# A change to a kernel

A Trainium2 kernel in raw Bass. Each change is traced through the code before it is run; then its result is given, and at the end why.

## The inputs

From the reference program:

~~~python
D_MODEL = 1024
BATCH = 1
SEQ = 256
DEPTH = 1
D_MIX = D_MODEL
D_POOL = D_MIX // 2
D_ATTN = D_MIX - D_POOL
POOL_WINDOWS = (2, 4, 8, 16)
N_POOL_GROUPS = len(POOL_WINDOWS)
POOL_GROUP_DIM = D_POOL // N_POOL_GROUPS
HEAD_DIM = 64
N_HEADS = D_ATTN // HEAD_DIM
DILATION_PAIRS = ((128, 1), (512, 4), (2048, 16))
Q_BLOCK = 128
D_PROJ_IN = D_POOL + 3 * D_ATTN
D_FF = 2816
N_MOD = 9
EPS = 1e-6
DEPTH_2 = 2
N_MIXERS = 2
N_HEADS_2 = D_MODEL // HEAD_DIM
MIX_WIDTH = N_HEADS_2 * HEAD_DIM
N_KV_A = max(1, N_HEADS_2 // 8)
N_KV_B = max(1, N_HEADS_2 // 4)
WINDOW = 128
MOBA_BLOCK = 256
MOBA_TOPK = 3
MOBA_Q_CHUNK = 16
ROPE_THETA = 10000.0
NORM_EPS = 1e-5
NEG = -1e30
N_LAYERS_A = (DEPTH_2 + 1) // 2
N_LAYERS_B = DEPTH_2 // 2
IN_A = 2 * MIX_WIDTH + 2 * N_KV_A * HEAD_DIM
IN_B = 2 * MIX_WIDTH + 2 * N_KV_B * HEAD_DIM
_drawn_inputs = setup_inputs
def setup_inputs(seed=0):
    out = dict(first_inputs(seed))
    for name, value in second_inputs(seed + 1).items():
        if name != "x":
            out[name + "_2"] = value
    return out
def setup_inputs(seed=0):
    import zlib
    import numpy as np
    out = dict(_drawn_inputs(seed))
    spreads = {}
    factors = {'b_ada': 2.69,
     'g_ffn1': 7.367,
     'g_mix': 4.872,
     'pool_scale': 5.284,
     'g_ffn2': 7.279,
     'norm_g_2': 8.0,
     'sinks_a_2': 5.317,
     'final_g_2': 2.943}
    for name, (base, spread) in spreads.items():
        noise = np.random.default_rng([zlib.crc32(name.encode()), seed]).standard_normal(out[name].shape)
        drawn = base * np.exp(spread * noise) if base else spread * noise
        out[name] = jnp.asarray(drawn.astype(out[name].dtype))
    for name, factor in factors.items():
        out[name] = (out[name] * factor).astype(out[name].dtype)
    return out
~~~

## The kernel

This version passes the check below. Parts that the changes do not touch are left out, as marked.

~~~python
from contextlib import ExitStack
import numpy as np
import concourse.bass as bass
from concourse import mybir
F32 = mybir.dt.float32
F32R = mybir.dt.float32r
ALU = mybir.AluOpType
ACT = mybir.ActivationFunctionType
AX_X = mybir.AxisListType.X
P = 128
S = 256
D = 1024
DC = D // P
F = 2816
UC = 256
UNIT = DC * UC
FB = F // UC
NS = 3
HD = 64
NEG = -1e30
EPS1, EPS2 = 1e-6, 1e-5
SCALE = HD ** -0.5
MOD_UNITS = 9 * D // UC
MOD_START = 2 * D // UC
SW = 384
C_IDENT, C_ROT, C_DIST, C_MULT, C_WIN, C_CAUSAL = 0, 128, 256, 640, 1024, 1408
C_COS, C_SIN, C_COUNT, C_END = 1792, 2048, 2304, 2368
def shape_constants():
    out = np.zeros((P, C_END), np.float32)
    out[:, C_IDENT:C_IDENT + P] = np.eye(P)
    for m in range(P):
        if m % HD < HD // 2:
            out[m + HD // 2, C_ROT + m] = -1.0
        else:
            out[m - HD // 2, C_ROT + m] = 1.0
    q = np.arange(P)[:, None]
    d = np.concatenate([q - np.arange(P)[None], P + q - np.arange(S)[None]], axis=1)
    out[:, C_DIST:C_DIST + SW] = np.maximum(d, 0)
    times = (d <= 128).astype(int) + (d % 4 == 0) + (d % 16 == 0)
    times = np.where(d >= 0, times, 0)
    out[:, C_MULT:C_MULT + SW] = np.where(times > 0, np.log(np.maximum(times, 1)), NEG)
    out[:, C_WIN:C_WIN + SW] = np.where((d >= 0) & (d < 128), 0.0, NEG)
    out[:, C_CAUSAL:C_CAUSAL + SW] = np.where(d >= 0, 0.0, NEG)
    inv = np.float32(10000.0) ** (-np.arange(0, HD, 2, dtype=np.float32) / np.float32(HD))
    ang = np.arange(S, dtype=np.float32)[None] * inv.astype(np.float32)[np.arange(P) % (HD // 2)][:, None]
    out[:, C_COS:C_COS + S] = np.cos(ang)
    out[:, C_SIN:C_SIN + S] = np.sin(ang)
    for g in range(4):
        w = 2 ** (g + 1)
        out[:, C_COUNT + 16 * g:C_COUNT + 16 * (g + 1)] = w / np.minimum(np.arange(16) + 1, w)
    return out
MIX_NORM = {"pool": 1, "window": 4, "causal": 5}
def mixer_plan():
    u, p, r, h, g, y, z = 3 * FB, 0, 0, 0, 0, 0, 0
    mods = MOD_START
    plans = {}
    for name in ("pool", "window", "causal"):
        steps = []
# ... lines 59 to 65 stand in the diff
            order += ["ROTK", "ROTQ", "Z0", "SC0"]
            for i in range(1, 4):
                order += [f"Q{i}", f"TPV{i - 1}", "ROTQ", f"Z{i}", f"SC{i}"]
            order += ["OUTA", "TPV3", "OUTB", "OUT1", "OUT2", "OUT3"]
        for what in order:
            kind, i = what.rstrip("0123456789"), what.lstrip("ABCDEFGHIJKLMNOPQRSTUVWXYZ")
            i = int(i) if i else 0
            st = dict(kind=kind, i=i, mixer=name)
            if kind in ("U", "K", "V", "KV", "Q", "Z", "W"):
                st.update(job=True, p=p, first=p == first_job)
                if kind == "Q":
                    q = p
                p += 1
                st["zs"] = z if kind == "Z" and i else 0
                z += kind == "Z"
                if kind == "W":
                    st["y"] = y
                    y += 1
                else:
                    st["u"] = u
                    u += 1
            elif kind in ("ROTK", "ROTQ"):
                st.update(r=r, p=p - 1 if kind == "ROTQ" else first_job)
                r += 1
            elif kind == "SC":
                st.update(h=h, local=h - first_head, rots=r, mods=mods, q=q)
                h += 4
            elif kind == "MOD":
                st["h"] = h
                mods = 22
            elif kind == "TPV":
                st.update(h=first_head + 4 * i, g=g, y=y, local=4 * i)
                g += 2
                y += 2
            elif kind in ("OUTA", "OUTB", "OUT"):
                st["u"] = u
                st["first_y"] = first_y
                if kind != "OUTA":
                    u += 1
            st["jobs"] = p
            st["zs_all"] = z
            steps.append(st)
        for st, after in zip(steps, steps[1:]):
            st["next"] = after
        if name == "pool":
            u += 3 * FB
        plans[name] = steps
    assert u == 3 * FB + 12 + 3 * FB + 13 + 14
    return plans, u
PLANS, UNITS = mixer_plan()
BY_ROWS = range(20, 32)
ADA_SLOT = {a: 1 if 9 <= a < 20 else a % 2 for a in range(MOD_START, MOD_UNITS)}
ADA_SLOT.update({a: (0, 2, 1)[(a - 20) % 3] for a in BY_ROWS})
def macc_slot(a):
    return a % 2 if a in BY_ROWS else ADA_SLOT[a]
def ada_landings(a):
    return 16 * sum(ADA_SLOT[n] == ADA_SLOT[a] for n in range(MOD_START, a + 1))
def products(a):
    return sum(n not in BY_ROWS for n in range(MOD_START, a + 1))
def slot_before(a):
    return max([n for n in range(MOD_START, a) if ADA_SLOT[n] == ADA_SLOT[a]], default=-1)
START_ORDER = (4, 0, 5, 1, 6, 2, 7, 3)
# ... lines 128 to 130 left out
def build(nc, x, c, w_ada, b_ada, g_ffn1, w1_gate, w1_up, w1_down, g_mix, w_in, w_pool, pool_scale, w_out,
          g_ffn2, w2_gate, w2_up, w2_down, g_final, norm_g_2, w_in_a_2, sinks_a_2, w_in_b_2, w_out_2,
          final_g_2, shape_consts, out):
    with ExitStack() as ctx:
# ... lines 135 to 138 left out
        raw = sb("raw", [P, NS, UNIT])
        whi = sb("whi", [P, NS, UNIT], F32R)
        wlo = sb("wlo", [P, NS, UNIT], F32R)
# ... lines 142 to 178 left out
        tiny = sb("tiny", [P, 4])
        junk = sb("junk", [P, 8])
# ... lines 181 to 215 left out
        landed = [sem(f"landed{s}") for s in range(NS)]
# ... lines 217 to 290 left out
        first_col = {"pool": dict(U=0, Q=512, K=1024, V=1536), "window": dict(Q=0, KV=1024, Z=1280),
                     "causal": dict(Q=0, K=1024, V=1280, Z=1536)}
# ... lines 293 to 295 left out
        def norm_shift(k, m):
            return mod[:, 24 * k + m:24 * k + m + 1] if k < 3 else tiny[:, 2:3]
# ... lines 298 to 302 left out
        def _(sp):
            def load_unit(u, view, add=0, reps=None):
                if u >= NS or reps is not None:
                    sp.wait_ge(lo_done, u - NS + 1 + (3 * reps if reps is not None else 0))
                sp.dma_start(raw[:, u % NS, :].rearrange("p (c n) -> p c n", c=view.shape[1]),
                             view).then_inc(landed[u % NS], 16)
            def load_ada(a, reps=None):
# ... lines 310 to 313 left out
                elif last >= 0:
                    sp.wait_ge(macc_done, last + 1 + (reps if reps is not None else 0))
                elif ADA_SLOT[a] == 2:
# ... lines 317 to 331 left out
            for f in range(2):
                base = FFN_UNIT[f]
                gate, up, down = ffn_w[f]
                if f == 1:
                    load_unit(base, gate[:, :, 0:UC])
# ... lines 337 to 340 left out
                if first:
                    sp.wait_ge(row_done, 6)
                    load_unit(2, gate[:, :, UC:2 * UC])
# ... lines 344 to 348 left out
                for start, end in ((1, 4), (4, FB - 1)) if first else ((0, 4), (4, FB - 1)):
                    with sp.Fori(start, end) as j:
                        u = base + 2
                        load_unit(u, gate[:, :, bass.ds(j * UC + UC, UC)], reps=j)
# ... lines 353 to 360 left out
                    elif end == 4:
# ... lines 362 to 368 left out
                for name in ("pool",) if first else ("window", "causal"):
                    for st in PLANS[name]:
                        if "u" not in st or st["kind"] == "OUTA":
                            continue
                        n = st["i"] if st["kind"] != "OUTB" else 0
                        if st["kind"] in ("OUTB", "OUT"):
# ... lines 375 to 390 left out
        def _(pool):
# ... lines 392 to 409 left out
            nc.gpsimd.memset(cpad[:, :, :], 0.0).then_inc(set_done, 1)
            pool.wait_ge(c_done, 1)
            product(8)
            product(9)
            with pool.Fori(0, FB - 1) as j:
                product(10, reps=j)
            def bias(h):
                if h >= 2:
                    pool.wait_ge(sm_read, h - 1)
                slope = 2.0 ** (-8.0 * (h + 1) / 8)
                link(nc.gpsimd.tensor_scalar(alibi[:, h % 2], consts[:, C_DIST:C_DIST + SW], -slope, None, ALU.mult))
                nc.gpsimd.tensor_tensor(alibi[:, h % 2], alibi[:, h % 2], consts[:, C_MULT:C_MULT + SW],
                                        ALU.add).then_inc(alibi_done, 1)
            def pooling(g):
                src = tmp[:, g]
                own = tmp[:, g, 8:8 + S]
                for i in range(g + 1):
                    to = pw[:, i % 2]
                    link(nc.gpsimd.tensor_tensor(to[:, 8:8 + S], src[:, 8:8 + S], src[:, 8 - 2 ** i:8 - 2 ** i + S],
                                                 ALU.add))
                    src = to
                win = src[:, 8:8 + S]
                link(nc.gpsimd.tensor_scalar(win, win, 1.0 / 2 ** (g + 1), None, ALU.mult))
                link(nc.gpsimd.tensor_tensor(win[:, 0:16], win[:, 0:16],
                                             consts[:, C_COUNT + 16 * g:C_COUNT + 16 * (g + 1)], ALU.mult))
                ins = nc.gpsimd.tensor_tensor(own, win, own, ALU.subtract)
                ins.then_inc(pooled, 1)
                pool.wait_ge(pooled, g + 1)
            add_squares(1)
            pool.wait_ge(tables_in, 16)
            bias(0)
            bias(1)
            pool.wait_ge(hlo_done, FB)
            link(nc.gpsimd.memset(tmp[:, :, 0:8], 0.0))
            for st in PLANS["pool"]:
                if st["kind"] == "U":
                    pool.wait_ge(job_out, st["p"] + 1)
                    pooling(2 * st["i"])
                    pooling(2 * st["i"] + 1)
                elif st["kind"] == "SC":
                    for h in range(max(2, 4 * st["i"]), 4 * st["i"] + 4):
                        bias(h)
            add_squares(2)
            for a in range(32, MOD_UNITS):
                product(a)
            for k in range(3, 6):
                add_squares(k)
        @block.scalar
        def _(act):
            def high(u, reps=None, by=None):
                if u >= UNITS:
                    return
                n = 16 * (u // NS + 1)
                act.wait_ge(landed[u % NS], n + 16 * reps if reps is not None else n)
                nc.scalar.activation(whi[:, u % NS], raw[:, u % NS], ACT.Copy).then_inc(hi_done, 1)
            def squares(k, chunks=range(DC)):
                for m in chunks:
                    act.wait_ge(res_done, DC * k + m + 1)
                    if m >= 4:
                        if k == 0:
                            act.wait_ge(ss_done, m - 3)
# ... lines 471 to 476 stand in the diff
                act.wait_ge(ss_done, DC + 5 * k)
                eps = tiny[:, 0:1] if k <= 3 else tiny[:, 1:2]
                nc.scalar.activation(std[:, :], ss_ps, ACT.Sqrt, bias=eps, scale=1.0 / D).then_inc(std_done, 1)
            def norm_high(k, chunks=range(DC)):
                for m in chunks:
                    act.wait_ge(t_done, DC * tnum[k] + m + 1)
                    nc.scalar.activation(nhi[:, m], tn[:, m % 4], ACT.Identity,
                                         bias=norm_shift(k, m)).then_inc(nhi_done, 1)
            def job(st):
                act.wait_ge(job_done, st["p"] + 1)
                bank = acc[st["p"] % 2]
                pair = bank[:, :].rearrange("p (b n) -> p b n", b=2)
                kind, i, mixer = st["kind"], st["i"], st["mixer"]
                if kind == "U":
                    ins = nc.scalar.activation(tmp[:, 2 * i:2 * i + 2, 8:8 + S], pair, ACT.Copy)
                elif kind == "K":
                    to = kd[:, 2 * i:2 * i + 2] if mixer == "pool" else kraw[:, :, :]
                    ins = nc.scalar.activation(to, pair, ACT.Copy)
                elif kind == "V":
                    ins = nc.scalar.activation(vv[:, :, UC * i:UC * (i + 1)], pair, ACT.Copy)
                elif kind == "KV":
                    nc.scalar.activation(kraw[:, 0], bank[:, 0:S], ACT.Copy)
                    ins = nc.scalar.activation(vv[:, :, 0:P], bank[:, S:2 * S].rearrange("p (b n) -> p b n", b=2),
                                               ACT.Copy)
                elif kind == "Q":
                    ins = nc.scalar.activation(qT[:, :, :] if mixer == "pool" else qraw[:, :, :], pair, ACT.Copy,
                                               scale=SCALE)
                elif kind == "Z":
                    if i:
                        act.wait_ge(og_done, z_pairs[mixer] + 2 * i)
                    ins = nc.scalar.activation(sz[:, :, :], pair, ACT.Tanh, scale=0.5)
                else:
                    if i:
                        act.wait_ge(ylo_done, st["y"])
                    for n in range(2):
# ... lines 512 to 518 stand in the diff
                    nc.scalar.activation(yhi[:, 2 * i:2 * i + 2], kraw[:, :, :], ACT.Copy).then_inc(yhi_done, 1)
                else:
                    high(st["u"] + NS)
            def duplicate(st):
                act.wait_ge(rope_done, st["r"] + 1)
                for half in range(2):
                    for src in range(2):
                        if st["mixer"] == "window":
                            to, of = kd[64 * half:64 * half + 64, src], kraw[64 * src:64 * src + 64, 0]
                        else:
                            to, of = kd[64 * half:64 * half + 64, src::2], kraw[64 * src:64 * src + 64, :]
                        ins = nc.scalar.activation(to, of, ACT.Copy)
                ins.then_inc(kd_done, 1)
            def softmax(st, heads=range(4)):
                for n in heads:
                    h = st["h"] + n
                    s = h % 4
                    act.wait_ge(nm_done, h + 1)
                    if st["mixer"] == "window":
                        head = st["local"] + n
                        nc.scalar.activation(esink[:, s], nm[:, s], ACT.Exp, bias=sinks[:, head:head + 1])
                    for b, (lo, up) in enumerate(((0, P), (P, SW))):
                        ins = nc.scalar.activation(prob[:, s, lo:up], prob[:, s, lo:up], ACT.Exp,
                                                   bias=nm[:, s, b:b + 1], accum_out=den[:, s, b:b + 1])
                    ins.then_inc(ex_done, 1)
            def probabilities(st, n):
                h = st["h"] + n
                act.wait_ge(tp_done, h + 1)
                nc.scalar.activation(probT[:, h % 2], tp[h % 2][:, 0:SW], ACT.Copy).then_inc(pt_done, 1)
            def outputs(st, early):
                if not early:
                    probabilities(st, 0)
                    probabilities(st, 1)
                probabilities(st, 2)
                probabilities(st, 3)
                for n in range(2):
                    g = st["g"] + n
                    act.wait_ge(og_done, g + 1)
                    nc.scalar.activation(yhi[:, y_chunk(st, n)], og[:, g % 2], ACT.Copy).then_inc(yhi_done, 1)
            def mixer(name):
                before = None
                for st in PLANS[name]:
                    if st["kind"] == "Q" and st["next"]["kind"] == "TPV":
                        probabilities(st["next"], 0)
# ... lines 563 to 588 stand in the diff
                        if name == "causal":
                            act.wait_ge(fin_mm, j + 1)
                        else:
                            k = MIX_NORM[name] + 1
                            act.wait_ge(delta, DC * RESIDUAL[k] + 2 * j + 2)
                            if j == 0:
                                load_sqrt(k)
                            squares(k, range(2 * j, 2 * j + 2))
                        if j < 3 or name == "causal":
                            high(st["u"] + NS)
                    before = st
            def ffn(f):
                base, n0 = FFN_UNIT[f], FB * f
                done = (FB * 3 - 1) * f
                def silu(i, reps=None):
                    add = reps if reps is not None else 0
                    if n0 + i > 0:
                        act.wait_ge(hid_done, n0 + i + add)
                    nc.scalar.activation(silu_g, sc[0][:, :].rearrange("p (b n) -> p b n", b=2),
                                         ACT.Silu).then_inc(silu_done, 1)
                def hidden_high(i, reps=None, buf=0):
                    act.wait_ge(hid_done, n0 + i + 1 + (reps if reps is not None else 0))
                    nc.scalar.activation(hid_hi[buf][:, :, :], hidden, ACT.Copy).then_inc(hhi_done, 1)
                act.wait_ge(ffn_used, done + 1)
                silu(0)
                high(base + 3)
                act.wait_ge(ffn_used, done + 2)
                high(base + 4)
                hidden_high(0)
                u = base + 2
                with act.Fori(0, FB - 2) as j:
                    act.wait_ge(ffn_used, 3 * j + (done + 3))
                    silu(1, reps=j)
                    high(u + 3, reps=j)
                    act.wait_ge(ffn_used, 3 * j + (done + 4))
                    high(u + 4, reps=j)
                    act.wait_ge(ffn_used, 3 * j + (done + 5))
                    hidden_high(1, reps=j)
                    high(u + 5, reps=j)
                n = FB - 2
                act.wait_ge(ffn_used, 3 * n + done + 3)
                silu(n + 1)
                high(u + 3 * n + 3)
                act.wait_ge(ffn_used, 3 * n + done + 4)
                hidden_high(n + 1, buf=1)
                high(u + 3 * n + 4)
                act.wait_ge(ffn_used, 3 * n + done + 5)
                high(u + 3 * n + 5)
                load_sqrt(FFN_NORM[f] + 1)
                squares(FFN_NORM[f] + 1)
            for at, g in ((8, g_mix), (16, g_ffn2), (32, norm_g_2), (48, pool_scale)):
                rows = g.rearrange("a (k p) -> (a k) p", p=P)
                act.dma_start(rowsB[at:at + rows.shape[0], :], rows).then_inc(rows_in, 16)
            act.dma_start(rowsB[24:32, :], g_final.rearrange("(k p) -> k p", p=P)).then_inc(rows_in, 16)
            act.wait_ge(gains_done, 2)
            act.wait_ge(set_done, 4)
            nc.scalar.activation(cpad[:, :, 0], gainT[:, 52:60], ACT.Silu).then_inc(c_done, 1)
            load_sqrt(0)
            squares(0)
            deviation(0)
            nc.scalar.activation(junk[:, 6:7], tiny[:, 0:1], ACT.Silu)
            norm_high(0, range(0, 6))
            high(0)
            norm_high(0, range(6, 8))
            high(1)
            high(2)
# ... lines 655 to 660 stand in the diff
            norm_high(2)
            high(FFN_UNIT[1] + 2)
            ffn(1)
            deviation(3)
            high(FFN_UNIT[1] + 3 * FB + 2)
# ... lines 666 to 675 stand in the diff
            for j in range(4):
                act.wait_ge(fin_mm, j + 1)
                for b in range(2):
                    ins = nc.scalar.activation((sq, tn)[j // 2][:, 2 * (j % 2) + b],
                                               out_acc["last"][j][:, b * S:(b + 1) * S], ACT.Square,
                                               accum_out=fss[:, b, j:j + 1])
                ins.then_inc(fss_done, 1)
            act.wait_ge(fsum_done, 1)
            nc.scalar.activation(fst[:, 1], fst[:, 0], ACT.Sqrt, bias=tiny[:, 1:2], scale=1.0 / D).then_inc(fstd_done, 1)
        @block.vector
        def _(dve):
            steps = [0]
            def link(ins):
                steps[0] += 1
                ins.then_inc(dve_step, 1)
                dve.wait_ge(dve_step, steps[0])
            def low(u, reps=None):
                if u >= UNITS:
                    return
                dve.wait_ge(hi_done, u + 1 + (3 * reps if reps is not None else 0))
                nc.vector.tensor_tensor(wlo[:, u % NS], raw[:, u % NS], whi[:, u % NS].bitcast(F32),
                                        ALU.subtract).then_inc(lo_done, 1)
            def residual(k, chunks=range(DC)):
                for m in chunks:
                    dve.wait_ge(delta, DC * RESIDUAL[k] + 2 * (m // 2) + 2)
                    bank = acc[m // 2] if k in (1, 3) else out_acc[RESIDUAL[k]][m // 2]
                    upd = bank[:, (m % 2) * S:(m % 2 + 1) * S]
                    if k == 5:
                        ins = nc.vector.tensor_tensor(hT[:, m], upd, hT[:, m], ALU.add)
                    else:
                        gate = mod[:, 40 + m:41 + m] if k == 2 else gate_h[:, k // 2, m:m + 1]
                        ins = nc.vector.scalar_tensor_tensor(out=hT[:, m], in0=upd, scalar=gate, in1=hT[:, m],
                                                             op0=ALU.mult, op1=ALU.add)
                    ins.then_inc(res_done, 1)
            def inverse_deviation(k):
                dve.wait_ge(std_done, k + 1)
                link(nc.vector.reciprocal(rstd[:, :], std[:, :]))
            def normalise(k):
                if k > 0:
                    inverse_deviation(k)
                for m in range(DC + 1):
                    if m < DC:
                        if k == 3:
                            nc.vector.scalar_tensor_tensor(out=hT[:, m], in0=hT[:, m], scalar=norm_gain(k, m),
                                                           in1=rstd[:, :], op0=ALU.mult,
                                                           op1=ALU.mult).then_inc(res_done, 1)
                            continue
                        if m >= 4:
                            dve.wait_ge(nlo_done, DC * tnum[k] + m - 3)
                        nc.vector.scalar_tensor_tensor(out=tn[:, m % 4], in0=hT[:, m], scalar=norm_gain(k, m),
                                                       in1=rstd[:, :], op0=ALU.mult, op1=ALU.mult).then_inc(t_done, 1)
                    if m > 0 and k != 3:
                        n = m - 1
                        dve.wait_ge(nhi_done, DC * tnum[k] + n + 1)
                        nc.vector.scalar_tensor_tensor(out=nlo[:, n], in0=tn[:, n % 4], scalar=norm_shift(k, n),
                                                       in1=nhi[:, n].bitcast(F32), op0=ALU.add,
                                                       op1=ALU.subtract).then_inc(nlo_done, 1)
            def reduce_products(a, reps=None):
                add = reps if reps is not None else 0
                dve.wait_ge(prod_done, products(a) + add)
                slot = macc_slot(a)
                last = max([n for n in range(a) if (n % 2 if n < MOD_START else macc_slot(n)) == slot], default=-1)
# ... lines 738 to 741 left out
            def mod_out(a, count=2, reps=None):
                n = 2 * count
                dve.wait_ge(mod_cols, a + count + (reps if reps is not None else 0))
                late = reps is None and 19 <= a
                ps = (mod3_ps if late and 22 <= a < 30 else mod2_ps if late and a != 32 else mod1_ps)[:, 0:n]
# ... lines 747 to 782 left out
            def job(st):
# ... lines 784 to 788 left out
                elif st["kind"] == "Q" and st["next"]["kind"] in ("TPV", "ROTK") or st["next"]["kind"] == "SC":
                    pass
                else:
                    low(st["u"] + NS)
# ... lines 793 to 809 left out
                nc.vector.tensor_tensor(to, a, b, ALU.add).then_inc(rope_done, 1)
            def masked_max(st, n):
                h = st["h"] + n
                s = h % 4
                dve.wait_ge(sc_done, h + 1)
                if st["mixer"] == "pool":
                    dve.wait_ge(alibi_done, h + 1)
                    mask = alibi[:, h % 2]
                else:
                    at = C_WIN if st["mixer"] == "window" else C_CAUSAL
                    mask = consts[:, at:at + SW]
                for b, (lo, up) in enumerate(((0, P), (P, SW))):
                    ins = nc.vector.tensor_tensor_reduce(out=prob[:, s, lo:up], in0=sc[h % 2][:, lo:up],
                                                         in1=mask[:, lo:up], scale=1.0, scalar=NEG,
                                                         op0=ALU.add, op1=ALU.max, accum_out=mx[:, s, b:b + 1])
                ins.then_inc(sm_read, 1)
                dve.wait_ge(sm_read, h + 1)
                if st["mixer"] == "window":
                    head = st["local"] + n
                    nc.vector.tensor_scalar(nm[:, s], mx[:, s], sinks[:, head:head + 1], -1.0, ALU.max,
                                            ALU.mult).then_inc(nm_done, 1)
                else:
                    nc.vector.tensor_scalar(nm[:, s], mx[:, s], -1.0, None, ALU.mult).then_inc(nm_done, 1)
            def divide(st, n):
                h = st["h"] + n
                s = h % 4
                dve.wait_ge(ex_done, h + 1)
                if st["mixer"] == "window":
                    link(nc.vector.tensor_tensor(den[:, s], den[:, s], esink[:, s], ALU.add))
                link(nc.vector.reciprocal(rden[:, s], den[:, s]))
                for b, (lo, up) in enumerate(((0, P), (P, SW))):
                    ins = nc.vector.tensor_scalar(prob[:, s, lo:up], prob[:, s, lo:up], rden[:, s, b:b + 1], None,
                                                  ALU.mult)
                ins.then_inc(p_done, 1)
            def outputs(st):
                for n in range(2):
                    g = st["g"] + n
                    dve.wait_ge(pv_done, g + 1)
                    dve.wait_ge(ylo_done, st["y"] + n - 1)
                    o = o_ps[n][:, 0:S]
                    if st["mixer"] == "pool":
                        ins = nc.vector.tensor_copy(og[:, g % 2], o)
                    else:
                        ins = nc.vector.scalar_tensor_tensor(out=og[:, g % 2], in0=o, scalar=0.5, in1=sz[:, n],
                                                             op0=ALU.mult, op1=ALU.mult)
                    ins.then_inc(og_done, 1)
                    ch = y_chunk(st, n)
                    dve.wait_ge(yhi_done, st["y"] + n + 1)
                    nc.vector.tensor_tensor(ylo[:, ch], og[:, g % 2], yhi[:, ch].bitcast(F32),
                                            ALU.subtract).then_inc(ylo_done, 1)
            def mixer(name):
                before, query = None, None
                for st in PLANS[name]:
                    kind = st["kind"]
                    if kind == "Q":
                        query = st
                    if st.get("job"):
                        job(st)
                    elif kind in ("ROTK", "ROTQ"):
                        rope(st)
                        if kind == "ROTQ":
                            low(query["u"] + NS)
# ... lines 872 to 881 stand in the diff
                            masked_max(st, 2)
                            divide(st, 1)
# ... lines 884 to 894 stand in the diff
                        if st["i"] < 3 or name == "causal":
                            low(st["u"] + NS)
                    elif kind == "ROW":
                        copy_late_row(st["i"])
                    elif kind == "MOD":
                        mod_out(st["i"])
                    before = st
            def gate(st):
                dve.wait_ge(job_out, st["p"] + 1)
                pair = acc[st["p"] % 2][:, :].rearrange("p (b n) -> p b n", b=2)
                nc.vector.scalar_tensor_tensor(out=sz[:, :, :], in0=sz[:, :, :], scalar=1.0, in1=pair, op0=ALU.add,
                                               op1=ALU.mult).then_inc(z_done, 1)
            def ffn(f):
                base, n0 = FFN_UNIT[f], FB * f
                done = (FB * 3 - 1) * f
                up_ps = sc[1][:, :].rearrange("p (b n) -> p b n", b=2)
                def hidden_product(i, reps=None):
                    add = reps if reps is not None else 0
                    dve.wait_ge(silu_done, n0 + i + 1 + add)
                    if n0 + i > 0:
                        dve.wait_ge(hlo_done, n0 + i + add)
                    nc.vector.tensor_tensor(hidden, silu_g, up_ps, ALU.mult).then_inc(hid_done, 1)
                def hidden_low(i, reps=None, buf=0):
                    dve.wait_ge(hhi_done, n0 + i + 1 + (reps if reps is not None else 0))
                    nc.vector.tensor_tensor(hid_lo[buf][:, :, :], hidden, hid_hi[buf][:, :, :].bitcast(F32),
                                            ALU.subtract).then_inc(hlo_done, 1)
                low(base + 3)
                dve.wait_ge(ffn_used, done + 2)
                hidden_product(0)
                low(base + 4)
                hidden_low(0)
                if f == 0:
                    reduce_products(8)
                    reduce_products(9)
                    mod_out(8, 1)
                for start, end in ((0, FB - 2),) if f == 0 else ((0, 2), (2, 6), (6, FB - 2)):
                    with dve.Fori(start, end) as j:
                        u = base + 2
                        low(u + 3, reps=j)
                        dve.wait_ge(ffn_used, 3 * j + (done + 4))
                        hidden_product(1, reps=j)
                        low(u + 4, reps=j)
                        hidden_low(1, reps=j)
                        low(u + 5, reps=j)
                        if f == 0:
                            mod_out(9, 1, reps=j)
                            reduce_products(10, reps=j)
                    if end == 2:
                        reduce_products(32)
                        reduce_products(33)
                    elif end == 6:
                        mod_out(32)
                        reduce_products(34)
                        reduce_products(35)
                n = FB - 2
                u = base + 2 + 3 * n
                low(u + 3)
                dve.wait_ge(ffn_used, 3 * n + done + 4)
                hidden_product(n + 1)
                hidden_low(n + 1, buf=1)
                low(u + 4)
                low(u + 5)
# ... lines 957 to 974 left out
            nc.vector.memset(tiny[:, 0:1], EPS1)
            nc.vector.memset(tiny[:, 1:2], EPS2)
            nc.vector.memset(tiny[:, 2:3], 0.0).then_inc(set_done, 1)
# ... lines 978 to 986 left out
            for i in range(4):
                if i:
                    copy_row(2 * i)
                if i == 3:
                    low(0)
# ... lines 992 to 994 left out
            low(1)
            low(2)
# ... lines 997 to 999 left out
            low(FFN_UNIT[0] + 3 * FB + 2)
# ... lines 1001 to 1005 left out
            low(FFN_UNIT[1] + 2)
            ffn(1)
            normalise(3)
            low(FFN_UNIT[1] + 3 * FB + 2)
# ... lines 1010 to 1013 left out
            low(PLANS["causal"][0]["u"] + 2)
# ... lines 1015 to 1026 left out
        def _(pe):
# ... lines 1028 to 1039 left out
            def sums_within(k, n):
                if n == 6:
                    sum_squares(k, None, True)
                elif n == 7:
# ... lines 1044 to 1103 left out
            def job(st):
# ... lines 1105 to 1121 left out
                if kind == "V" and st["next"]["kind"] == "SC":
                    scores(st["next"], (0, 1))
                if kind == "V":
                    ins = project_rows(bank, u % NS, 0, UC, 0)
                elif kind == "KV":
                    project(bank, u % NS, k, chunks=(0,))
                    ins = project_rows(bank, u % NS, P, P, S)
                elif kind == "Q" and st["next"]["kind"] == "TPV":
                    project(bank, u % NS, chunks=(0,))
# ... lines 1131 to 1133 left out
                    transposes(st["next"], 0)
                    transposes(st["next"], 1)
                    ins = project(bank, u % NS, chunks=(1,))
                elif kind == "Z":
                    project(bank, u % NS, chunks=(0,))
                    scores(st["next"], (0, 1))
                    ins = project(bank, u % NS, chunks=(1,))
                else:
                    ins = project(bank, u % NS, k)
# ... lines 1143 to 1193 left out
            def attend(st, early):
                if not early:
# ... lines 1196 to 1200 left out
                if st["next"]["kind"] == "ROTQ":
                    rotate(st["next"])
# ... lines 1203 to 1206 left out
            def out_product(st, j, m, chunks, first, last):
                hi, lo = rows8(whi, st["u"] % NS), rows8(wlo, st["u"] % NS)
# ... lines 1209 to 1216 left out
            def out_rows(st, j, b, chunks, last):
                hi, lo = rows8(whi, st["u"] % NS), rows8(wlo, st["u"] % NS)
# ... lines 1219 to 1234 left out
            def out_step(st, before):
# ... lines 1236 to 1238 left out
                early, late = range(0, 6), range(6, 8)
                if kind in ("OUTA", "OUT"):
                    pe.wait_ge(lo_done, st["u"] + 1)
                    pe.wait_ge(job_out, st["jobs"] - (kind == "OUTA"))
                    if kind == "OUT" and st["zs_all"]:
                        pe.wait_ge(z_done, st["zs_all"])
                if last_layer:
                    if kind == "OUTA":
                        residual_rows(0)
                        out_rows(st, 0, 0, early, False)
                        out_rows(st, 0, 1, early, False)
# ... lines 1250 to 1253 left out
                    if kind == "OUTB":
                        out_rows(st, 0, 0, late, True)
                        ins = out_rows(st, 0, 1, late, True)
# ... lines 1257 to 1263 left out
                if kind == "OUTA":
                    out_product(st, 0, 0, early, True, False)
                    if st["mixer"] == "pool":
                        scores(before, (2, 3))
                    out_product(st, 0, 1, early, False, False)
                    return
                if kind == "OUTB":
                    out_product(st, 0, 0, late, False, True).then_inc(delta, 1)
                    out_product(st, 0, 1, late, False, True).then_inc(delta, 1)
# ... lines 1273 to 1278 left out
            def mixer(name):
                before = None
                for st in PLANS[name]:
# ... lines 1282 to 1284 left out
                    elif kind in ("ROTK", "ROTQ"):
                        if before["kind"] != "TPV":
                            rotate(st)
                    elif kind == "SC":
                        if st["next"]["kind"] == "OUTA" and name == "pool":
                            scores(st, (0, 1))
                        else:
                            scores(st, (2, 3) if before["kind"] in ("Z", "V") else range(4))
                    elif kind == "TPV":
                        attend(st, before["kind"] == "Q")
                    elif kind in ("OUTA", "OUTB", "OUT"):
                        out_step(st, before)
                    elif kind == "ROW":
                        late_rows(st["i"])
                    elif kind == "MOD":
# ... lines 1300 to 1306 left out
                    before = st
            def ffn(f):
                base, n0, k = FFN_UNIT[f], FB * f, FFN_NORM[f]
                def gate(u, i, reps=None, norm=None):
                    add = reps if reps is not None else 0
                    pe.wait_ge(lo_done, u + 1 + 3 * add)
                    if n0 + i > 0:
                        pe.wait_ge(silu_done, n0 + i + add)
                    if norm == 0:
                        project(sc[0], u % NS, norm, over=range(0, 2))
                        pair_sums(3)
                    project(sc[0], u % NS, norm, over=range(2 if norm == 0 else 0, DC)).then_inc(ffn_used, 1)
                def up(u, i, reps=None):
# ... lines 1320 to 1323 left out
                    project(sc[1], u % NS).then_inc(ffn_used, 1)
                def down(u, i, reps=None, buf=0):
                    add = reps if reps is not None else 0
                    hi, lo = rows2(whi, u % NS), rows2(wlo, u % NS)
# ... lines 1328 to 1337 left out
                gate(base, 0, norm=k)
                up(base + 1, 0)
                gate(base + 2, 1)
# ... lines 1341 to 1349 left out
                for start, end in ((1, FB - 1),) if f == 0 else ((1, 3), (3, FB - 1)):
                    with pe.Fori(start, end) as j:
                        gate(base + 2, 1, reps=j)
# ... lines 1353 to 1415 left out
def heads_before_rotations():
    done = 0
    for name in ("pool", "window", "causal"):
        for st in PLANS[name]:
            if st["kind"] == "TPV":
                done = st["h"] + 4
            elif st["kind"] in ("ROTK", "ROTQ"):
# ... lines 1423 to 1442 left out
~~~

## The check

Each version is built for the chip and then run in the instruction-level simulator with its race detector on. The run must end, and the outputs must be finite and agree with the reference within bounds. A version can fail by a data race, a semaphore race, a deadlock, NaN or inf, wrong values, a read of memory that it has not written, or a refusal by the build. The simulator fills memory that was never written with NaN and refuses most reads of bytes that still belong to an earlier tile.

## Change 1, to the kernel above

~~~diff
--- before.py
+++ after.py
@@ -59,7 +59,7 @@
         first_job, first_head, first_pair, first_y, first_rot = p, h, g, y, r
         if name == "pool":
             order = ["U0", "ROW23", "U1", "MOD22", "ROW24", "K0", "ROW25", "K1", "MOD24", "ROW26", "V0", "ROW27", "Q0",
-                     "MOD26", "ROW28", "V1", "SC0", "W0", "W1", "Q1", "TPV0", "SC1", "OUTA", "TPV1", "OUTB", "ROW29",
+                     "MOD26", "ROW28", "W0", "W1", "V1", "SC0", "Q1", "TPV0", "SC1", "OUTA", "TPV1", "OUTB", "ROW29",
                      "OUT1", "MOD28", "ROW30", "OUT2", "ROW31", "OUT3", "MOD30"]
         else:
             order = ["KV0", "Q0"] if name == "window" else ["K0", "V0", "Q0"]
@@ -471,6 +471,8 @@
                         else:
                             act.wait_ge(sqs_done, 3 * (k - 1) + max(m - 4, 1))
                     nc.scalar.activation(sq[:, m % 4], hT[:, m], ACT.Square).then_inc(sq_done, 1)
+            def load_exp():
+                nc.scalar.activation(junk[:, 6:7], tiny[:, 0:1], ACT.Exp)
             def load_sqrt(n):
                 nc.scalar.activation(junk[:, n:n + 1], tiny[:, 0:1], ACT.Sqrt)
             def deviation(k):
@@ -512,7 +514,7 @@
                         ch = 48 + 2 * i + n
                         ins = nc.scalar.activation(kraw[:, n], pair[:, n], ACT.Copy, scale=gainT[:, ch:ch + 1])
                 ins.then_inc(job_out, 1)
-                if kind == "Z" or (kind == "Q" and st["next"]["kind"] == "TPV"):
+                if kind == "Z" or (kind == "Q" and st["next"]["kind"] == "TPV") or (kind == "V" and st["next"]["kind"] == "SC"):
                     return
                 if kind == "W":
                     act.wait_ge(job_out, st["p"] + 1)
@@ -563,26 +565,29 @@
                         probabilities(st["next"], 1)
                         if before["kind"] == "SC" and name != "pool":
                             high(before["after"] + NS)
-                    if st["kind"] == "Z":
+                    if st["kind"] == "Z" or st["kind"] == "V" and st["next"]["kind"] == "SC":
                         pass
                     elif st.get("job"):
                         job(st)
                     elif st["kind"] == "ROTK":
                         duplicate(st)
                     elif st["kind"] == "SC":
-                        if before["kind"] == "Z":
+                        if before["kind"] in ("Z", "V"):
                             softmax(st, (0, 1))
                             job(before)
                             softmax(st, (2, 3))
                             st["after"] = before["u"]
-                            if st["next"]["kind"] != "Q":
+                            if before["kind"] == "V" or st["next"]["kind"] != "Q":
                                 high(before["u"] + NS)
                         else:
                             softmax(st)
+                            high(st["late"] + NS)
                     elif st["kind"] == "TPV":
                         early = before["kind"] == "Q"
                         outputs(st, early)
-                        if early:
+                        if early and name == "pool":
+                            st["next"]["late"] = before["u"]
+                        elif early:
                             high(before["u"] + NS)
                     elif st["kind"] in ("OUTB", "OUT"):
                         j = st["i"]
@@ -655,6 +660,7 @@
             ffn(0)
             deviation(1)
             norm_high(1)
+            load_exp()
             high(FFN_UNIT[0] + 3 * FB + 2)
             mixer("pool")
             deviation(2)
@@ -666,10 +672,12 @@
             squares(4)
             deviation(4)
             norm_high(4)
+            load_exp()
             act.wait_ge(late_in, 32)
             mixer("window")
             deviation(5)
             norm_high(5)
+            load_exp()
             high(PLANS["causal"][0]["u"] + 2)
             mixer("causal")
             load_sqrt(7)
@@ -872,10 +880,11 @@
                     elif kind == "SC":
                         masked_max(st, 0)
                         masked_max(st, 1)
-                        if before["kind"] == "Z":
+                        if before["kind"] in ("Z", "V"):
                             divide(st, 0)
                             divide(st, 1)
-                            gate(before)
+                            if before["kind"] == "Z":
+                                gate(before)
                             masked_max(st, 2)
                         else:
                             divide(st, 0)
@@ -884,11 +893,9 @@
                         masked_max(st, 3)
                         divide(st, 2)
                         divide(st, 3)
-                        low(before["u"] + NS) if before["kind"] in ("Z", "V") else None
+                        low((before if before["kind"] in ("Z", "V") else query)["u"] + NS)
                     elif kind == "TPV":
                         outputs(st)
-                        if name == "pool" and before["kind"] == "Q":
-                            low(before["u"] + NS)
                     elif kind in ("OUTB", "OUT"):
                         if name != "causal":
                             residual(MIX_NORM[name] + 1, range(2 * st["i"], 2 * st["i"] + 2))
~~~

### Trace

1. The hunks in order.
 - Pool order: `W0`, `W1` now precede `V1`, `SC0`. This alters `p` of three jobs (banks `acc[p % 2]`).
 - `load_exp` is added, writing `junk[:, 6:7]` from `tiny[:, 0:1]`.
 - ACT `job`: a `V` followed by `SC` returns before `high`.
 - ACT `mixer`: that `V` is deferred into `SC`, between heads 0,1 and 2,3. The `high` of Q1 moves from TPV0 to SC1 through `late`.
 - Three calls of `load_exp`.
 - DVE `SC`: a `V` predecessor takes the divide-first branch without `gate`. The `low` of Q1 moves from TPV0 to SC1.

2. Plan numbers. `W` takes a `p` and a `y` but no `u`. New `p`: U0 0, U1 1, K0 2, K1 3, V0 4, Q0 5, W0 6, W1 7, V1 8, Q1 9; V1 was 6, W0 7, W1 8. With base 3*FB = 33, `u` stays U0 33, U1 34, K0 35, K1 36, V0 37, Q0 38, V1 39, Q1 40, OUTB 41, OUT1 42, OUT2 43, OUT3 44. W0 and W1 keep `y` 0 and 1, and TPV0 keeps 2. The SP loader skips steps without `u`, so load order is unchanged.

3. Does `job_out` still count in `p` order? ACT runs W0 (7), W1 (8), then at V1 `pass`, at SC0 `softmax(st, (0, 1))`, `job(before)` (9), `softmax(st, (2, 3))`, and later Q1 (10). The order holds. SC0 has `q` = 5 and SC1 has `q` = 9, as before. OUTA waits `job_out` for `st["jobs"] - 1` = 9, which covers V1 writing `vv` before TPV1 reads heads 4 to 7. Previously the same 9 covered W1, which is now earlier.

4. Can the deferred V1 job stall the ring? PE at V1 has `if kind == "V" and st["next"]["kind"] == "SC": scores(st["next"], (0, 1))`, then projects into acc[0], then SC0 does `scores(st, (2, 3) ...)`. Heads 0 and 1 need Q0's `job_out` 6, already given. DVE does `masked_max` 0 and 1 and raises `nm_done` to 2. ACT does those exponentials, and DVE divides 0 and 1 on `ex_done`. ACT then waits `job_done` 9, which needs unit 39 ready: `high(39)` and `low(39)` follow K1 (36 + 3), before any of this. DVE's `masked_max(st, 2)` waits `sc_done` 3, which PE supplies after its projection; nothing printed there waits on ACT's job 8. Bias 2 and 3 on Pool wait `sm_read` 1 and 2, both raised by heads 0 and 1. No cycle appears.

5. Can W before SC0 stall? W needs the pooled rows. Pool handles U0 and U1 (`pooling` 0 to 3) before `bias(2)`, and those wait only for `job_out` 1 and 2. ACT's W1 waits `ylo_done` 1, which DVE gives in its own W0 step, placed before W1 and SC0 in its stream. PE, ACT, DVE and Pool all take the same plan order. It closes. The body of PE's `W` branch and DVE's `W` branch is left out; they take `st` indices that keep their relation.

6. Bank of the moved jobs. Position 6 in the stream still uses acc[0], 7 acc[1], 8 acc[0], 9 acc[1]; only the kinds changed. V1 reuses W0's bank. The wait guarding that is in left-out lines, indexed by job. W0's `job_out` 7 is raised on ACT before V1, independent of SC0, so any job-indexed wait can be met.

7. The unit sequence on ACT. `hi_done` is a running count, so `high` must go up by one. Q0 does 41 (next is MOD, no early return). V1 returns early, then SC0 does `high(before["u"] + NS)` = 42, because `before["kind"] == "V"` satisfies the condition. Q1 returns early; TPV0 sets `st["next"]["late"]` = 40. The next step of TPV0 is the SC1 dictionary itself, so SC1 does `high(43)`. OUTB, OUT1 and OUT2 do 44, 45, 46. No number is skipped or doubled.

8. The sequence on DVE. Q0 does 41. V1 has next kind `SC`, so `job` passes; SC0 does `low(42)`. Q1 passes; TPV0 no longer does `low`; SC1 has `before` = TPV0, so `query` = Q1 and `low(43)` follows. Then 44, 45, 46. `query` was set at Q1, and Q1's dictionary carries `u`.

9. Overwrites. Could `high(42)` overwrite whi slot 0 while PE reads unit 39? ACT passed `job_done` 9 in `job(before)`, after PE's V1 matmuls, and those waited for the low part. `high(43)` in slot 1 follows job Q1's `job_done` 10. `low(42)` waits `hi_done` 43, so wlo follows the same chain. SP's raw 42 waits `lo_done` 40, and raw 43 waits 41; both came long before.

10. Does the moved `low(43)` block DVE? It waits `hi_done` 44, which ACT issues after the SC1 softmax. That needs `nm_done` 8, issued by DVE earlier in SC1. Heads 6 and 7 come from PE's `scores(before, (2, 3))` in OUTA, after `out_product` over chunks 0 to 5. Those need unit 41 (`low` at Q0) and the y chunks of W0, W1 and TPV0, all before SC1 on DVE. PE needs unit 43 only at OUT2.

11. Window and causal. Every SC there follows a Z, so the `else` with `late` never runs; `gate` stays inside `if before["kind"] == "Z"` at its old place. Causal `V0` is followed by `Q0`, so it is not deferred. `elif early` keeps their `high`, and `low` evaluates to Z's unit as before.

12. `load_exp`. Column 6 lies in the 8 columns of `junk`; `tiny[:, 0:1]` is set by DVE and already feeds the Silu preload. Nobody reads `junk`. Are its repeated writes unordered? All are on ACT, a strict FIFO queue by the Trainium skill (PSUM Partial Sum Buffer). Between two of them ACT raises `nhi_done`, DVE waits for it and ACT waits for DVE's later counts, so completion is also chained. Exp is finite at 1e-6.

13. Buffers touched in new order. `kraw` and yhi chunks 0 to 3 are written before V1 and SC0 instead of after. Within the pool mixer only W writes `kraw`; SC0 touches prob, den, nm and mx. Any aliasing among these would stand in left-out allocation lines; nothing printed shows one.

14. Forecast: no fault is met. The riskiest new access is `high(before["u"] + NS)` after the deferred V1, overwriting whi slot 0. It closes with `act.wait_ge(job_done, st["p"] + 1)`, and the running counts 42, 43, 44 agree on ACT and DVE. The residual risk is in the left-out W branches and in aliases.

Verdict before the run: it passes the check (chance of passing: 86 in 100).

### Result

The version passed the check. It also gave the right result on a Trainium2 chip.

## Why change 1 passed

A near version deadlocked:

~~~text
DeadlockException: Deadlock detected!
simulate(): machine quiescent with 44 timeline(s) still parked — deadlock:
  core 0 I-2075: parked on SemWait { wait: SyncWait { sync_type: semaphore, id: 103, ant_name: Some("hi_done"), wait_mode: sem_ge_imm, wait_value: Some(85), wait_reg: None }, receive_overhead_ns: 7 }
  core 0 I-322: parked on SemWait { wait: SyncWait { sync_type: semaphore, id: 104, ant_name: Some("lo_done"), wait_mode: sem_ge_imm, wait_value: Some(85), wait_reg: None }, receive_overhead_ns: 0 }
[cut]
~~~

From that version to this one:

~~~diff
--- before.py
+++ after.py
@@ -586,6 +586,8 @@
                         early = before["kind"] == "Q"
                         outputs(st, early)
-                        if early:
+                        if early and name == "pool":
                             st["next"]["late"] = before["u"]
+                        elif early:
+                            high(before["u"] + NS)
                     elif st["kind"] in ("OUTB", "OUT"):
                         j = st["i"]
~~~

It holds because every unit still gets exactly one `high` on ACT. `low(u)` waits `hi_done` for u + 1, a running count, so one lost `high` starves DVE; that rule comes from the code.

In the pool mixer the step TPV0 parks Q1's unit number, 40, in `st["next"]["late"]`, and the next step is SC1, whose `before` is TPV0. Its `else` branch therefore runs `high(st["late"] + NS)` = `high(43)`, matching DVE's `low(43)` at the end of SC1.

In window and causal the step after an early TPV is ROTQ, and every SC follows a Z, so a parked number is never read. `elif early:` with `high(before["u"] + NS)` keeps their call in place.

The near version lacked that line. The window starts at unit 78, so Q1 is unit 81 and TPV0 should run `high(84)`, the 85th. Without it `hi_done` stays at 84. At the following ROTQ, DVE's `low(query["u"] + NS)` waits `hi_done` 85, the message's first parked wait. DVE then never reaches SC1, so ACT stalls in its softmax. The wait on `lo_done` 85 is the missing `low(84)`; likely SP loading unit 87.

The trace in hindsight. The deciding work is in steps 7, 8 and 11: 42, 43, 44 follow without a gap on ACT and DVE, and "`elif early` keeps their `high`". Step 11 gives this line one clause and step 14 ranks a slot overwrite as riskiest; the near run shows the lost `high` was an easy way to break.

Step 5 is false in "those wait only for `job_out` 1 and 2": `pooling` also waits `pooled` 1 to 4, counts Pool raises itself, so its conclusion stands.

Steps 5, 6, 12 and 13 rested partly on left-out lines: the W branches on PE and DVE, the bank guard, readers of `junk`, and aliases. The pass settles those doubts for the simulator, and the chip's right result agrees.

To carry over. When a call that feeds a running count is moved to a later step through a parked value, check for each mixer's step order that the step receiving the value is the one that reads it, and that each unit's call still happens once.
